# A change to a kernel

A Trainium2 kernel in raw Bass. Each change is traced through the code before it is run; then its result is given, and at the end why.

## The inputs

From the reference program:

~~~python
D_MODEL = 1024
BATCH = 1
SEQ = 128
DEPTH = 2
DEC_BATCH = 1
DEC_SEQ = 256
PAST_LEN = 128
GRID_W = 64
CHUNK = 128
Q_BLOCK = 128
EPS = 1e-6
ALPHA = (2 * DEPTH) ** 0.25
BETA = (8 * DEPTH) ** -0.25
W_A = D_MODEL // 2
DK_A = 64
DV_A = 64
H_A = W_A // DV_A
HD_B = 64
H_B = (D_MODEL // 2) // HD_B
KV_B = H_B // 4
ROPE_THETA = 10000.0
D_INNER = 2 * D_MODEL
HD_C = 64
H_C = D_INNER // HD_C
NG_C = 4
HPG_C = H_C // NG_C
D_STATE = 128
CONV_W = 3
CONV_CH = D_INNER + 2 * NG_C * D_STATE
D_FF = 2816
N_EXPERTS = 8
TOP_K = 2
D_FF_E = 1408
MIX_SIZES = (W_A, W_A, W_A, W_A, 4 * H_A, H_B * HD_B, KV_B * HD_B, KV_B * HD_B)
SSD_SIZES = (D_INNER, CONV_CH, 2 * H_C)
kernel_name = 'hybrid_mlstm_gqa_ssd_moe_diffusion_step'
~~~

The reference program's inputs, by name, type and shape:

~~~text
x_prompt: float32 [1, 128, 1024]
x_sample: float32 [1, 256, 1024]
cache_k_l0: float32 [1, 128, 2, 64]
cache_v_l0: float32 [1, 128, 2, 64]
state_mlstm_c_l0: float32 [1, 2, 8, 64, 64]
state_mlstm_n_l0: float32 [1, 2, 8, 64]
state_mlstm_m_l0: float32 [1, 2, 8]
state_ssd_l1: float32 [1, 2, 32, 64, 128]
c: float32 [1, 1024]
c_ctx: float32 [1024]
ada_w_l0: float32 [1024, 6144]
ada_b_l0: float32 [6144]
mix_w_in_l0: float32 [1024, 2848]
mlstm_gate_b_l0: float32 [4, 8]
mlstm_norm_g_l0: float32 [512]
q_norm_g_l0: float32 [64]
k_norm_g_l0: float32 [64]
mix_w_out_l0: float32 [1024, 1024]
ln1_g_l0: float32 [1024]
ln1_b_l0: float32 [1024]
ln2_g_l0: float32 [1024]
ln2_b_l0: float32 [1024]
ffn_w1_l0: float32 [1024, 2816]
ffn_w3_l0: float32 [1024, 2816]
ffn_w2_l0: float32 [2816, 1024]
ada_w_l1: float32 [1024, 6144]
ada_b_l1: float32 [6144]
ssd_w_in_l1: float32 [1024, 5184]
ssd_conv_w_l1: float32 [3, 3072]
ssd_conv_b_l1: float32 [3072]
ssd_dt_bias_l1: float32 [2, 32]
ssd_a_log_l1: float32 [2, 32]
ssd_d_l1: float32 [32]
ssd_norm_g_l1: float32 [2048]
ssd_w_out_l1: float32 [2048, 1024]
ln1_g_l1: float32 [1024]
ln1_b_l1: float32 [1024]
ln2_g_l1: float32 [1024]
ln2_b_l1: float32 [1024]
router_w_l1: float32 [1024, 8]
router_b_l1: float32 [8]
moe_w1_l1: float32 [8, 1024, 1408]
moe_w3_l1: float32 [8, 1024, 1408]
moe_w2_l1: float32 [8, 1408, 1024]
~~~

## The kernel

This version passes the check below. Parts that the changes do not touch are left out, as marked.

~~~python
from collections import namedtuple
from contextlib import ExitStack
import numpy as np
import concourse.bass as bass
from concourse import mybir
F32 = mybir.dt.float32
BF16 = mybir.dt.bfloat16
F32R = mybir.dt.float32r
I32 = mybir.dt.int32
ALU = mybir.AluOpType
ACT = mybir.ActivationFunctionType
X = mybir.AxisListType.X
P = 128
# ... lines 14 to 17 left out
C = T // P
# ... lines 19 to 67 left out
CI = {}
_at = 0
for _n, _w in (("ident", 128), ("ropec", 128), ("ropes", 128),
# ... lines 71 to 101 left out
def build(nc, i, o):
    ctx = ExitStack()
    with ctx:
# ... lines 105 to 131 left out
        ps = ctx.enter_context(nc.psum_tensor("ps", [P, 8, 512], F32))
        ident = cons[:, CI["ident"][0]:CI["ident"][1]]
# ... lines 134 to 160 left out
        tokk = wa.take(C * 512).rearrange("p (c n) -> p c n", c=C)
# ... lines 162 to 164 left out
        qkr = qkr_flat.rearrange("p (c n) -> p c n", c=C)
# ... lines 166 to 170 left out
        kaT = wa.take(4 * P)
# ... lines 172 to 179 left out
        sa.at = 0
        pexp = sa.take(2 * 896).rearrange("p (b n) -> p b n", b=2)
        pexpT = sa.take(2 * 896).rearrange("p (b n) -> p b n", b=2)
        sa.at = 0
        kw = sa.take(4 * 512).rearrange("p (u h d) -> p u h d", u=4, h=HA)
        sa.at = 0
# ... lines 186 to 219 left out
        hsq = qkr.rearrange("p c n -> p (c n)")[:, 0:HA * C * HD].rearrange("p (h c d) -> p h c d", h=HA, c=C)
# ... lines 221 to 232 left out
        fh.at = 2 * D
# ... lines 234 to 250 left out
        conv_end, wb.at = wb.at, conv_at
# ... lines 252 to 255 left out
        wb.at = conv_end
# ... lines 257 to 288 left out
        ra.at = 0
# ... lines 290 to 389 left out
        def S(name):
            name = SECOND[name][0] if name in SECOND else name
            if name not in sems:
                sems[name] = ctx.enter_context(nc.semaphore(name))
            return sems[name]
# ... lines 395 to 417 left out
            def done(self, ins, sem, count):
                ins.then_inc(sem, 1)
                self.eng.wait_ge(sem, count)
# ... lines 421 to 518 left out
        def _(gp):
# ... lines 520 to 537 left out
            gp.dma_start(kaT[:, P:2 * P], i["cache_kT"]).then_inc(S("misc_in"), 16)
# ... lines 539 to 710 left out
        def _(act):
# ... lines 712 to 768 left out
            for h in range(H_ATT):
# ... lines 770 to 782 left out
                if h in (1, 3):
                    n = h // 2
                    tokens_out(3 + n, lambda c: tokk[:, c, n * 256:(n + 1) * 256])
# ... lines 786 to 788 left out
            for c in range(C):
                act.wait_ge(S("tr_mm"), ADA_PE + c + 1)
# ... lines 791 to 1243 left out
        def _(v):
# ... lines 1245 to 1375 left out
            twins = ident.rearrange("p (e w h) -> p e w h", e=2, w=2)
            step(V.tensor_tensor(sel2[:, :].rearrange("p (e h) -> p e h", e=2), twins[:, :, 0, :], twins[:, :, 1, :],
                                 ALU.add))
            step.done(V.tensor_copy(identb16[:, :], ident), S("b16_ready"), 1)
            v.wait_ge(S("cond_ready"), 1)
            ada_first()
            v.wait_ge(S("tr_mm"), ADA_PE)
            modulations(0, 0, 2 * KB, 1)
            v.wait_ge(S("x_in"), 16)
            modulate(0, 0, 0)
            step(V.memset(vaug[:, :, :, HD:VA], 1.0))
            ada_rest(4)
            v.wait_ge(S("soft_log"), 1)
            step(V.scalar_tensor_tensor(glf, ps[:, 7, 0:T], 0.0, gtmp, ALU.min, ALU.subtract))
            def lanes(e):
                return slice(2 * HC * e, 2 * HC * (e + 1))
            def run(ap, e, c):
                if e == 0:
                    return ap[lanes(0), c * P:(c + 1) * P]
                return ap[lanes(1), (c + 1) * P - 1:(c * P - 1 if c else None):-1]
            def remainders(dst, src, sign):
                step(V.tensor_scalar(dst, src, sign, None, ALU.mult))
                for r in (slice(HC, 2 * HC), slice(3 * HC, P)):
                    step(V.scalar_tensor_tensor(dst[r, :], src[r, :], sign, dst[r, :].bitcast(F32),
                                                ALU.mult, ALU.subtract))
            for e in range(2):
                for c in range(C):
                    step(V.tensor_tensor_scan(run(gb1, e, c), onesf[lanes(e), :], run(glf, e, c), 0.0,
                                              ALU.mult, ALU.add))
            step(V.tensor_tensor(gli, ps[:, 6, 0:T], gb1, ALU.subtract))
            def running_max(e, c, initial):
                step(V.tensor_tensor_scan(run(gmax, e, c), run(gli, e, c), run(gli, e, c), initial,
                                          ALU.max, ALU.max))
                last = c * P + (P - 1 if e == 0 else 0)
                step(V.tensor_copy(mlast[lanes(e), c:c + 1], gmax[lanes(e), last:last + 1]))
                step(V.tensor_tensor(mnew[lanes(e), c:c + 1], mlast[lanes(e), c:c + 1], gb1[lanes(e), last:last + 1],
                                     ALU.add))
            step(V.memset(mprev, 0.0))
            v.wait_ge(S("misc_in"), 16 * 7)
            for e in range(2):
                running_max(e, 0, 0.0)
                first, second = (1, 2) if e == 0 else (2, 1)
                step(V.tensor_copy(mprev[lanes(e), first:first + 1], mrow[lanes(e), :]))
                running_max(e, first, mrow[lanes(e), :])
                step(V.tensor_copy(mprev[lanes(e), second:second + 1], mnew[lanes(e), first:first + 1]))
                running_max(e, second, mnew[lanes(e), first:first + 1])
            remainders(maxhl, gmax, -1.0)
            def chunks(ap):
                return ap.rearrange("p (c t) -> p c t", c=C)
            step(V.tensor_tensor(chunks(rows[:, 0, :]), chunks(gmax), wide(mprev, 2, P), ALU.subtract))
            step(V.tensor_tensor(rows[:, 1, :], gmax, gb1, ALU.add))
            step(V.tensor_tensor(chunks(rows[:, 2, :]), chunks(gli), wide(mlast, 2, P), ALU.subtract))
            step.done(V.tensor_tensor(decay, mprev, mlast, ALU.subtract), S("exp_in"), 1)
            ada_rest(2)
            v.wait_ge(S("qk_moments"), 1)
            sq30 = rope1.rearrange("p c (h d) -> p (c h) d", d=HD)
            qk = toka[:, :, 0:640]
            step.done(V.tensor_reduce(rstat, sq30, X, ALU.add), S("qk_var"), 1)
            v.wait_ge(S("qk_moments"), 2)
            step(V.reciprocal(rstat, rstat2))
            for c in range(C):
                qc = toka[:, c, 0:640].rearrange("p (h d) -> p h d", d=HD)
                step(V.tensor_tensor(qc, qc, wide(rstat[:, 10 * c:10 * c + 10], 2, HD), ALU.mult))
            step(V.tensor_tensor(qk, qk, wide(qkg, 1, C), ALU.mult))
            step(V.tensor_copy(knew_v, toka[:, 0, KA:KA + P]))
            def paired(ap):
                return ap.rearrange("p (j w d) -> p w j d", w=2, d=HD)
            def plain(ap):
                return ap.rearrange("p (w j d) -> p w j d", w=2, d=HD)
            step(V.tensor_copy(paired(qkr[:, 0, 0:512]), plain(toka[:, 0, 0:512])))
            step(V.tensor_copy(qkr[:, 0, 512:640], toka[:, 0, 512:640]))
            for c in (1, 2):
                cosr = con("ropec")[:, (c - 1) * HD:c * HD]
                sinr = con("ropes")[:, (c - 1) * HD:c * HD].rearrange("p (a b f) -> p a b f", a=2, b=2)
                step(V.tensor_tensor(rope1[:, c, :].rearrange("p (h d) -> p h d", d=HD),
                                     toka[:, c, 0:640].rearrange("p (h d) -> p h d", d=HD),
                                     wide(cosr, 1, 10), ALU.mult))
                x4 = toka[:, c, 0:640].rearrange("p (h a b f) -> p h a b f", a=2, b=2, f=16)
                y4 = rope2[:, c, :].rearrange("p (h a b f) -> p h a b f", a=2, b=2, f=16)
                for b in range(2):
                    step(V.tensor_tensor(y4[:, :, :, b, :], x4[:, :, :, 1 - b, :],
                                         wide(sinr[:, :, b, :], 1, 10), ALU.mult))
                step(V.tensor_tensor(paired(qkr[:, c, 0:512]), plain(rope1[:, c, 0:512]),
                                     plain(rope2[:, c, 0:512]), ALU.add))
                k = V.tensor_tensor(qkr[:, c, 512:640], rope1[:, c, 512:640], rope2[:, c, 512:640], ALU.add)
                if c == 1:
                    step(k)
            step.done(k, S("qk_ready"), 1)
            for c in range(C):
                v.wait_ge(S("qkT_mm"), c + 1)
                step(V.tensor_copy(qaT[:, :, c * P:(c + 1) * P], ps[:, c, :].rearrange("p (j t) -> p j t", j=4)))
            v.wait_ge(S("qkT_mm"), 4)
            step(V.tensor_copy(kaT[:, 0:P], ps[:, 5, 0:P]))
            step.done(V.tensor_copy(kaT[:, 2 * P:4 * P], ps[:, 5, 2 * P:4 * P]), S("qkT_ready"), 1)
            def att_max(h):
                a = h % 2
                v.wait_ge(S("att_mm"), h + 1)
                if h >= 2:
                    v.wait_ge(S("exp_ready"), 3 * (h - 1))
                src = (ps[:, 0, 384:512], ps[:, 0, 0:384], ps[:, 1, 0:384])
                for u in range(3):
                    step(V.tensor_reduce(negmax[:, a, u:u + 1], src[u], X, ALU.max))
                step.done(V.tensor_scalar_mul(negmax[:, a, :], negmax[:, a, :], -SCALE), S("max_ready"), h + 1)
            att_max(0)
            for h in range(H_ATT):
                v.wait_ge(S("attT_mm"), h + 1)
                if h >= 2:
                    v.wait_ge(S("pv_mm"), h - 1)
                step.done(V.tensor_copy(pexpT[:, h % 2, 0:512], ps[:, 2, :]), S("attT_dve"), h + 1)
                if h + 1 < H_ATT:
                    att_max(h + 1)
                ada_rest(1)
                v.wait_ge(S("pv_mm"), h + 1)
                step(V.reciprocal(rrec[:, h, :], rsum[:, h, :]))
                step.done(V.tensor_tensor(hcat_att[:, :, h * HD:(h + 1) * HD],
                                          ps[:, 4, 0:C * HD].rearrange("p (c d) -> p c d", c=C),
                                          wide(rrec[:, h, :], 2, HD), ALU.mult), S("att_ready"), h + 1)
                ada_rest(1)
            v.wait_ge(S("cols_mm"), 1)
            blocks12 = ps[:, 5:8, :].rearrange("p a b -> p (a b)").rearrange("p (q c e x) -> p q c e x", q=4, c=C, e=2)
            for q in range(4):
                k = V.tensor_copy(cols[:, q, :, :].rearrange("p (e c) h -> p c e h", e=2), blocks12[:, q, :, :, 0:HA])
                if q < 3:
                    step(k)
            step.done(k, S("cols_ready"), 1)
            UNITS = ((0, 0), (0, 1), (1, 0), (2, 1))
            v.wait_ge(S("tok_free"), 5)
            for u, (c, e) in enumerate(UNITS):
                step.done(V.tensor_tensor(kw[:, u, :, :], tokk[:, c, :].rearrange("p (h d) -> p h d", d=HD),
                                          wide(cols[:, 3, 3 * e + c, :], 2, HD), ALU.mult), S("kw_ready"), u + 1)
            for e, c in ((0, 1), (1, 2)):
                step.done(V.tensor_scalar(dspread[lanes(e), :], con("pm")[lanes(e), :], decay[lanes(e), c:c + 1], None,
                                          ALU.mult), S("dspread_ready"), e + 1)
            v.wait_ge(S("dcol_mm"), 1)
            step.done(V.tensor_copy(dcol, ps[:, 4, 400:408].rearrange("p (e j) -> p e j", e=2)), S("dspread_ready"), 3)
            for u, (c, e) in enumerate(UNITS):
                if u >= 2:
                    step(V.tensor_tensor(cst[:, 1, e, :, :], cst[:, 0, e, :, :], wide(dcol[:, e, :], 2, VA),
                                         ALU.mult))
                v.wait_ge(S("state_mm"), u + 1)
                for n in range(2):
                    part = ps[:, 1 + 2 * (u % 2) + n, 0:4 * VA].rearrange("p (j w v) -> p j w v", j=2, w=2)
                    for w in range(2):
                        r = slice(HD * w, HD * w + HD)
                        j2 = slice(2 * n, 2 * n + 2)
                        if u < 2:
                            k = V.tensor_copy(cnew[r, e, j2, :], part[r, :, w, :])
                        else:
                            k = V.tensor_tensor(cst[r, 1, e, j2, :], part[r, :, w, :], cst[r, 1, e, j2, :], ALU.add)
                        if (n, w) != (1, 1):
                            step(k)
                step.done(k, S("state_ready"), u + 1)
            den3 = den.rearrange("p (h u) -> p h u", h=HA)
            den2u = den2.rearrange("p (h u) -> p u h", h=HA)
            numf = num.rearrange("p h u v -> p (h u) v")[:, :, 0:HD]
            hf = hsum.rearrange("p h c d -> p (h c) d")
            hm = hmean.rearrange("p h c -> p (h c)")
            hv = hvar.rearrange("p h c -> p (h c)")
            hsqf = hsq.rearrange("p h c d -> p (h c) d")
            def pair_scaled(a):
                hs, us = slice(2 * a, 2 * a + 2), slice(12 * a, 12 * a + 12)
                step(V.tensor_copy(den3[:, hs, :], num[:, hs, :, HD]))
                step(V.scalar_tensor_tensor(den2[:, us], den[:, us], -1.0, den[:, us], ALU.mult, ALU.max))
                step(V.tensor_tensor(den2u[:, :, hs], den2u[:, :, hs], cols[:, 2, :, hs], ALU.max))
                step(V.reciprocal(den[:, us], den2[:, us]))
                step(V.tensor_tensor(numf[:, us, :], numf[:, us, :], wide(den[:, us], 2, HD), ALU.mult))
            def pair_mean(a):
                hs, cs = slice(2 * a, 2 * a + 2), slice(6 * a, 6 * a + 6)
                step(V.tensor_tensor(hsum[:, hs], num[:, hs, 0:3, 0:HD], num[:, hs, 3:6, 0:HD], ALU.add))
                step(V.tensor_reduce(hm[:, cs], hf[:, cs, :], X, ALU.add))
                step(V.tensor_scalar_mul(hm[:, cs], hm[:, cs], 1.0 / HD))
            def half_centered(a):
                cs = slice(12 * a, 12 * a + 12)
                step.done(V.tensor_tensor(hf[:, cs, :], hf[:, cs, :], wide(hm[:, cs], 2, HD), ALU.subtract),
                          S("h_moments"), a + 1)
            for h in range(HA):
                for e in range(2):
# ... lines 1553 to 2267 left out
        def _(pe):
# ... lines 2269 to 2279 left out
            def ada_turn(t):
                pe.wait_ge(S("cact_ready"), t + 2)
                for j in range(2):
                    m = M.transpose(ps[:, 5, 4 * t + 2 * j:4 * t + 2 * j + 2], adarow[:, t % 2, j * P:(j + 1) * P],
                                    ident[0:2, 0:2])
                m.then_inc(S("tr_mm"), 1)
# ... lines 2286 to 2289 left out
            def moments(ln, *blocks):
                for b in blocks:
                    first = b == (0 if SUMMED[ln] == 0 else SUMMED[3] if ln == 3 else KB - 2)
                    last = ln < 3 and b == KB - 1
                    pe.wait_ge(S("dev_ready"), DEV * ln + b + 2)
                    m = M.matmul(ps[:, 6, 0:T], onesm[:, :], zT[:, b, :], start=first, stop=last)
                    if last:
                        m.then_inc(S("mean_mm"), 1)
                    pe.wait_ge(S("sq_ready"), (KB + 2) * ln + b + 1)
                    m = M.matmul(ps[:, 7, 0:T], onesm[:, :], sqT[:, b, :], start=first, stop=last)
                    if last:
                        m.then_inc(S("var_mm"), 1)
            def kept_warm(bank, n):
                for _ in range(n):
                    M.matmul(ps[:, bank, 0:T], onesm[:, :], cons[:, 0:T], start=True, stop=True)
            def sums(ln):
                pe.wait_ge(S("ax_ready"), ax_count(ln, "summed", 1))
                M.matmul(ps[:, 6, 0:T], onesm[:, :], dsums[ln], start=False, stop=False)
                M.matmul(ps[:, 7, 0:T], onesm[:, :], sqT[:, 0, :], start=False, stop=False)
            def after_block(ln, b, first):
                if b == first:
                    first_mean(ln)
                elif SUMMED[ln] and b == KB - 1:
                    moments(ln, KB - 2)
                    sums(ln)
                    moments(ln, KB - 1)
                elif not SUMMED[ln] and b > first:
                    moments(ln, *(range(b) if b == first + 1 else (b - 1,)))
                    if b == KB - 1:
                        moments(ln, b)
            pe.wait_ge(S("cact_ready"), 1)
            for t in range(ADA_PE):
                ada_rows(t)
                if t:
                    ada_turn(t - 1)
            ada_turn(ADA_PE - 1)
            pe.wait_ge(*tile_ready(FIRST["gate"]))
            w = slot(FIRST["gate"] % RING)
            for k in range(KB):
                pe.wait_ge(S("u_ready"), k + 1)
                m = M.matmul(ps[0:32, 2, 0:T], w[:, k * 32:(k + 1) * 32], uT[:, k, :], start=k == 0, stop=k == KB - 1)
            m.then_inc(S("gate_mm"), 1)
            def proj(t, part):
                g = FIRST["toka"] + t if t < 3 else FIRST["tokb"] + t - 3
                bank = 3 * (t % 2) if t < 3 else 5
                if part == 0:
                    pe.wait_ge(*tile_ready(g))
                    if t >= 2:
                        pe.wait_ge(S("tok_free"), 1 if t == 2 else t)
                for n in range(6 * part, 6 * part + 6):
                    c, k = n // KB, n % KB
                    m = M.matmul(ps[:, bank + c, 0:256], uT[:, k, c * P:(c + 1) * P],
                                 slot(g % RING)[:, k * 256:(k + 1) * 256], start=k == 0, stop=k == KB - 1)
                if part == 3:
                    m.then_inc(S("tok_mm"), 1)
            for t in range(3):
                for part in range(4):
                    proj(t, part)
                    if (t, part) == (0, 1):
                        pe.wait_ge(S("gates_moved"), 1)
                        for n in range(2):
                            m = M.matmul(ps[:, 6 + n, 0:T], con("spread", 32)[:, n * P:(n + 1) * P], gates32,
                                         start=True, stop=True)
                        m.then_inc(S("gate_mm"), 1)
            for j in range(4):
                g = FIRST["qm"] + j // 2
                pe.wait_ge(*tile_ready(g))
                if j == 0:
                    pe.wait_ge(S("tok_free"), 2)
                if j >= 2:
                    pe.wait_ge(S("qm_ready"), j - 1)
                for k in range(KB):
                    c0 = k * 256 + (j % 2) * P
                    m = M.matmul(ps[:, 3 + j % 2, 0:T], slot(g % RING)[:, c0:c0 + P], uT[:, k, :],
                                 start=k == 0, stop=k == KB - 1)
                m.then_inc(S("qm_mm"), 1)
            pe.wait_ge(S("tok_free"), 3)
            pe.wait_ge(S("qk_ready"), 1)
            for c in range(C):
                for j in range(4):
                    m = M.transpose(ps[:, c, j * P:(j + 1) * P], qkr[:, c, j * P:(j + 1) * P], ident)
                m.then_inc(S("qkT_mm"), 1)
# ... lines 2372 to 2378 stand in the diff
                j = h % 4
                r = slice(HD * (h // 4), HD * (h // 4) + HD)
                if h:
                    pe.wait_ge(S("exp_ready"), 3 * h)
                M.matmul(ps[:, 0, 384:512], qaT[r, j, 0:P], kaT[r, 0:P], start=True, stop=True)
                M.matmul(ps[:, 0, 0:384], qaT[r, j, P:2 * P], kaT[r, P:4 * P], start=True, stop=True)
                M.matmul(ps[:, 1, 0:384], qaT[r, j, 2 * P:3 * P], kaT[r, P:4 * P],
                         start=True, stop=True).then_inc(S("att_mm"), 1)
            def turn(h):
                pe.wait_ge(S("exp_ready"), 3 * h + 3)
                if h >= 1:
                    pe.wait_ge(S("attT_dve"), h)
                    pe.wait_ge(S("attT_act"), h)
                for n in range(7):
                    m = M.transpose(ps[:, 2 + n // 4, (n % 4) * P:(n % 4 + 1) * P],
                                    pexp[:, h % 2, n * P:(n + 1) * P], ident)
                m.then_inc(S("attT_mm"), 1)
            def values(h):
                pe.wait_ge(S("attT_dve"), h + 1)
                pe.wait_ge(S("attT_act"), h + 1)
                if h:
                    pe.wait_ge(S("att_ready"), h)
                kv = (h // 4) * HD
                out = ps[:, 4, 0:C * HD]
                keys = (vcache[:, kv:kv + HD], toka[:, 1, VAT + kv:VAT + kv + HD], toka[:, 2, VAT + kv:VAT + kv + HD])
                M.matmul(out[:, 0:HD], pexpT[:, h % 2, 0:P], toka[:, 0, VAT + kv:VAT + kv + HD], start=True, stop=True)
                for q in range(2):
                    for n in range(3):
                        c0 = P + (3 * q + n) * P
# ... lines 2408 to 2420 stand in the diff
            for n in range(12):
                q, c = n // C, n % C
# ... lines 2423 to 2432 stand in the diff
                    m = M.transpose(ps[:, bank, j * P:(j + 1) * P], src[:, c, j * P:(j + 1) * P], ident)
                m.then_inc(S("hcatT_mm"), 1)
            turn_out(hcat_att, 0, 3)
            turn_out(hcat_att, 1, 4)
            pe.wait_ge(S("kmT_ready"), 1)
            turn_out(hcat_att, 2, 0)
            pe.wait_ge(S("cols_ready"), 1)
            proj(7, 0)
            pe.wait_ge(S("kmT_ready"), 3)
            pe.wait_ge(S("hT_act"), 2)
            pe.wait_ge(S("dspread_ready"), 2)
            M.matmul(ps[:, 4, 400:408], con("selp"), dspread, start=True, stop=True).then_inc(S("dcol_mm"), 1)
            def state(u):
                c = (0, 0, 1, 2)[u]
                pe.wait_ge(S("kw_ready"), u + 1)
                if u == 1:
                    pe.wait_ge(S("dspread_ready"), 3)
                if u >= 2:
                    pe.wait_ge(S("state_ready"), u - 1)
                for j in range(4):
                    m = M.matmul(ps[:, 1 + 2 * (u % 2) + j // 2, (j % 2) * 2 * VA:(j % 2 + 1) * 2 * VA],
                                 kw[:, u, 2 * j:2 * j + 2, :].rearrange("p h d -> p (h d)"),
                                 vaug[:, c, 2 * j:2 * j + 2, :].rearrange("p h v -> p (h v)"), start=True, stop=True)
                m.then_inc(S("state_mm"), 1)
            state(0)
            state(1)
            proj(7, 1)
            state(2)
            state(3)
            pe.wait_ge(S("b16_ready"), 1)
            def pair(h):
                return slice(HD * (h % 2), HD * (h % 2) + HD)
            def mlstm_scores(h):
                r, j = pair(h), h // 2
                if h:
                    pe.wait_ge(S("pt_ready"), 2 * h)
                else:
                    pe.wait_ge(S("hT_act"), 3)
                    pe.wait_ge(S("state_ready"), 3)
                for c in range(C):
                    t = slice(c * P, (c + 1) * P)
                    m = M.matmul(ps[:, 0, t], kmT[r, j, t], qmT[r, j, t], start=True, stop=True)
                m.then_inc(S("sc_mm"), 1)
                for e in range(2):
                    if h:
                        pe.wait_ge(S("e_ready"), 2 * (h - 1) + e + 1)
                    M.matmul(ps[:, 1 + e, 0:T], sel2[:, e * HC + h:e * HC + h + 1].broadcast_to([P, P]), maxhl,
                             start=True, stop=False)
                    M.matmul(ps[:, 1 + e, 0:T], identb16[:, :], wide(maskb16[:, e, :], 1, C),
                             start=False, stop=True).then_inc(S("bc_mm"), 1)
            def mlstm_values(h):
                r, j = pair(h), h // 2
                pe.wait_ge(S("pt_ready"), 2 * h + 2)
                if h:
                    pe.wait_ge(S("num_ready"), 2 * h)
                else:
                    pe.wait_ge(S("state_ready"), 4)
                for e in range(2):
                    for c in range(C):
                        u = 3 * e + c
                        M.matmul(ps[:, 3, u * VA:(u + 1) * VA], pwt[:, h % 2, e, c * P:(c + 1) * P],
                                 vaug[:, c, h, :], start=True, stop=True)
                for e in range(2):
                    for c in (1, 2):
                        u = 2 * e + c - 1
                        which = (c - 1) if e == 0 else (2 - c)
                        m = M.matmul(ps[:, 4, u * VA:(u + 1) * VA], qmT[r, j, c * P:(c + 1) * P],
                                     cst[r, which, e, j, :], start=True, stop=True)
                m.then_inc(S("num_mm"), 1)
            def mixo(b, k0, k1):
                if k0:
                    pe.wait_ge(*tile_ready(FIRST["mixo"] + b // 2))
                w = slot((FIRST["mixo"] + b // 2) % RING)
                for k in range(k0, k1):
                    c0 = k * 2 * P + (b % 2) * P
                    m = M.matmul(ps[:, MBANK[b], 0:T], w[:, c0:c0 + P], hT0[:, k, :],
                                 start=k == KB // 2, stop=k == KB // 2 - 1)
                return m
            def turn_heads(j):
                for c in range(C):
                    m = M.transpose(ps[:, HBANK, c * P:(c + 1) * P], hcat[:, c, j * P:(j + 1) * P], ident)
                m.then_inc(S("hcatT_mm"), 1)
            mlstm_scores(0)
            proj(7, 2)
            for h in range(HA):
# ... lines 2518 to 2520 left out
                if h < 5:
                    proj(7 + (h + 3) // 4, (h + 3) % 4)
# ... lines 2523 to 2625 left out
            def turn_x(it, j):
                pe.wait_ge(S("xfeat_ready"), it * 8 + (j + 1))
                for c in range(C):
                    m = M.transpose(ps[:, 4 + j % 2, c * P:(c + 1) * P], xfeat[:, j % 2, c * P:(c + 1) * P], ident)
# ... lines 2630 to 2652 left out
            for q, src in ((0, rd), (1, rcum)):
                for c in range(C):
                    m = M.transpose(ps[:, 6 + q, c * P:(c + 1) * P], src[:, c * P:(c + 1) * P], ident)
            m.then_inc(S("ccol_mm"), 1)
            for n in range(19, 24):
# ... lines 2658 to 2660 left out
                if n == 21:
                    pe.wait_ge(S("ccol_ready"), 2)
                    for e in range(2):
                        t = (P - 1, 0)[e]
                        m = M.matmul(ps[:, 0, e * 3 * HC:(e + 1) * 3 * HC], ident[:, t:t + 1].broadcast_to([P, P]),
# ... lines 2666 to 2705 left out
            def turn_y(g):
# ... lines 2707 to 2709 left out
                for c in range(C):
                    for j in range(4):
                        m = M.transpose(ps[:, YTURN[g][c], j * P:(j + 1) * P], zg[g % 3][:, c, j * P:(j + 1) * P], ident)
# ... lines 2713 to 2764 left out
            for c in range(C):
                if c == 2:
                    pe.wait_ge(S("last_ready"), 1)
                for g in range(NG):
                    pe.wait_ge(S("bcT_ready"), g + 1)
                    m = M.transpose(ps[:, BTURN[c], g * P:(g + 1) * P], bcT[:, g, c * P:(c + 1) * P], ident)
# ... lines 2771 to 2825 left out
            for c in range(C):
                m = M.transpose(ps[:, 1, c * NE:(c + 1) * NE], lrow[:, c * P:(c + 1) * P], ident[0:NE, 0:NE])
            m.then_inc(S("route_mm"), 1)
            for c in range(C):
                for half in range(2):
                    if (c, half) == (2, 1):
                        continue
                    for j in range(4):
                        k = 4 * half + j
                        m = M.transpose(ps[:, 2 + 2 * c + half, j * P:(j + 1) * P],
                                        uT[:, k, c * P:(c + 1) * P], ident)
# ... lines 2837 to 2847 left out
            for j in range(4):
                m = M.transpose(ps[:, 2, j * P:(j + 1) * P], uT[:, 4 + j, 2 * P:3 * P], ident)
# ... lines 2850 to 2870 left out
            def expert_in(m, banks=(0, 1)):
                pe.wait_ge(S("rows_in_ready"), m + 1)
                pe.wait_ge(S("xrow_in"), m * 16)
                for n in range(2):
                    for k in range(4):
                        c0 = (4 * n + k) * P
                        e = M.transpose(ps[:, banks[n], k * P:(k + 1) * P], xrow[:, c0:c0 + P], ident)
                    e.then_inc(S("xe_mm"), 1)
            def halves_in(h, banks):
                pe.wait_ge(*since("xrow2_in", h * 16 + 16))
                for n in range(2):
                    for k in range(4):
                        c0 = (4 * n + k) * P
                        e = M.transpose(ps[:, banks[n], k * P:(k + 1) * P], xrow2[:, c0:c0 + P], ident)
# ... lines 2885 to 2891 left out
            def earlier_rows(b, first):
                for c in range(C):
                    m = M.matmul(ps[:, YBANK[b], c * P:(c + 1) * P], ytok[c][:, b * P:(b + 1) * P], ident,
# ... lines 2895 to 2943 left out
            def turn_h(x, n, need):
                pe.wait_ge(S("mh_ready"), x.m * 4 + need)
                bank = 4 + n if x.h is None else MAIN_TURN[n]
                for f in range(4 * n, min(4 * n + 4, FEB)):
                    e = M.transpose(ps[:, bank, (f % 4) * P:(f % 4 + 1) * P], he[:, f * P:(f + 1) * P], ident)
                e.then_inc(S("mhT_mm"), 1)
            def turn_halves(x, n, need):
                pe.wait_ge(*since("ph_ready", x.h * 4 + need))
                for f in range(4 * n, min(4 * n + 4, FEB)):
                    e = M.transpose(ps[:, HALF_TURN[n], (f % 4) * P:(f % 4 + 1) * P], he2[:, f * P:(f + 1) * P], ident)
# ... lines 2954 to 3073 left out
def constants():
# ... lines 3075 to 3077 left out
    put("ident", np.eye(P, dtype=np.float32))
# ... lines 3079 to 3096 left out
    at = 2 * HA * (a // (2 * HC)) + h
# ... lines 3098 to 3176 left out
~~~

## The check

Each version is built for the chip and then run in the instruction-level simulator with its race detector on. The run must end, and the outputs must be finite and agree with the reference within bounds. A version can fail by a data race, a semaphore race, a deadlock, NaN or inf, wrong values, a read of memory that it has not written, or a refusal by the build. The simulator fills memory that was never written with NaN and refuses most reads of bytes that still belong to an earlier tile. The race detector takes semaphore waits and drains, with what follows from them, as order. Queue order serves between TensorE's matmuls and transposes, except in the row-tile case below; on another engine it does not order a compute instruction's write after an earlier compute instruction's read, whatever the distance. It also counts as data races, when nothing orders them, two engines on one PSUM bank and 32-partition quadrant, reads included; two matmuls from different row tiles of one tiling mode into one bank and quadrant; and two Pool instructions in which different Q7 cores both read or both write the same 16 partitions, the cores being counted from each operand's start partition. A wait on an engine's compute instruction covers its earlier compute instructions. Most reads of SBUF or PSUM bytes last written under another tensor's name are refused, padding included.

## Change 1, to the kernel above

~~~diff
--- before.py
+++ after.py
@@ -2372,7 +2372,6 @@
             for c, at in ((0, 0), (1, 2), (2, 3)):
                 m = M.transpose(ps[:, 5, at * P:(at + 1) * P], qkr[:, c, 512:640], ident)
             m.then_inc(S("qkT_mm"), 1)
-            pe.wait_ge(S("qkT_ready"), 1)
             pe.wait_ge(S("qm_ready"), 4)
             pe.wait_ge(S("misc_in"), 16 * 7)
             def scores(h):
@@ -2408,13 +2407,24 @@
                         m = M.matmul(out[:, (q + 1) * HD:(q + 2) * HD], pexpT[:, h % 2, c0:c0 + P], keys[n],
                                      start=n == 0, stop=n == 2)
                 m.then_inc(S("pv_mm"), 1)
+            def keys_turned(c):
+                for j in range(4):
+                    m = M.transpose(ps[:, c, j * P:(j + 1) * P], tokk[:, c, j * P:(j + 1) * P], ident)
+                m.then_inc(S("tr_mm"), 1)
+            def quarter(n):
+                proj(3 + n // 4, n % 4)
+            quarter(0)
+            pe.wait_ge(S("qkT_ready"), 1)
             scores(0)
             for h in range(H_ATT):
-                proj(3 + h // 2, 2 * (h % 2))
+                quarter(2 * h + 1)
                 turn(h)
                 if h + 1 < H_ATT:
                     scores(h + 1)
-                proj(3 + h // 2, 2 * (h % 2) + 1)
+                    quarter(2 * h + 2)
+                else:
+                    keys_turned(0)
+                    keys_turned(1)
                 values(h)
             pe.wait_ge(S("rows_ready"), 1)
             pe.wait_ge(S("tok_free"), 7)
@@ -2423,10 +2433,7 @@
                 src = gli if q == 0 else rows[:, q - 1, :]
                 m = M.transpose(ps[:, 5 + n // 4, (n % 4) * P:(n % 4 + 1) * P], src[:, c * P:(c + 1) * P], ident)
             m.then_inc(S("cols_mm"), 1)
-            for c in range(C):
-                for j in range(4):
-                    m = M.transpose(ps[:, c, j * P:(j + 1) * P], tokk[:, c, j * P:(j + 1) * P], ident)
-                m.then_inc(S("tr_mm"), 1)
+            keys_turned(2)
             pe.wait_ge(S("att_ready"), H_ATT)
             def turn_out(src, c, bank):
                 for j in range(4):
~~~

### Trace

1. The diff, hunk by hunk.
   - Hunk 1 removes `pe.wait_ge(S("qkT_ready"), 1)` right after the transposes of q and k. The waits on `qm_ready` 4 and `misc_in` 112 stay.
   - Hunk 2 adds `keys_turned(c)` (banks 0 to 2, `tr_mm`) and `quarter(n)` = `proj(3 + n // 4, n % 4)`. It issues `quarter(0)` before the re-inserted `qkT_ready` wait and shifts the other quarters. In the last trip `keys_turned(0)` and `keys_turned(1)` stand before `values(7)`.
   - Hunk 3 replaces the loop of three key turns after `cols_mm` by `keys_turned(2)`.

2. Quarter count. Old order at trip h: parts 2h and 2h+1 of sixteen, so 0 to 15. New order: 0 before the loop; trip 0 gives 1, 2; trip 3 gives 7, 8; trip 6 gives 13, 14; trip 7 gives 15. Each of the sixteen is issued once and in order. `tok_mm` gets its increments at quarters 3, 7, 11 and 15, the same four. `tr_mm` still gets three increments, in the order c = 0, 1, 2.

3. `quarter(0)` in detail. It is `proj(3, 0)`, with `bank = 3 * (t % 2) if t < 3 else 5`, so bank 5. With part 0, n runs 0 to 5 and c = n // 8 = 0. Six matmuls with `start=k == 0` at n = 0 write `ps[:, 5, 0:256]`, all 128 partitions. Its waits are `tile_ready(g)` and `tok_free` 3. The same `tok_free` 3 was already waited for before the q/k transposes, so it adds nothing here.

4. What bank 5 holds at that point. Just before, PE ran `M.transpose(ps[:, 5, at * P:(at + 1) * P], qkr[:, c, 512:640], ident)` with at = 0, 2, 3, then incremented `qkT_mm` to 4. The results lie in columns 0:128, 256:384 and 384:512. Question: who reads them, and has that reader finished before `quarter(0)`?

5. The reader is VectorE: after `v.wait_ge(S("qkT_mm"), 4)` it runs `V.tensor_copy(kaT[:, 0:P], ps[:, 5, 0:P])` and then `V.tensor_copy(kaT[:, 2 * P:4 * P], ps[:, 5, 2 * P:4 * P])`, the second incrementing `qkT_ready`. Before them come three copies of banks 0 to 2 into `qaT`. So when PE passes its last k transpose, VectorE still has at least the two bank-5 copies to do, because they need `qkT_mm` 4 first.

6. Which waits stand between the transposes and `quarter(0)` on PE? `qm_ready` 4, `misc_in` 112, `tile_ready` and `tok_free` 3.
   - `qm_ready` answers the four `qm_mm` increments, all issued before the transposes; no printed VectorE line increments it. Its producer's lines are left out, but PE's own loop already needs its first two counts.
   - `misc_in` is raised by input DMAs, such as the load of `kaT[:, P:2 * P]`.
   - `tile_ready` concerns a weight slot of the ring; its definition is left out, and its use is a weight load.
   - Nothing in the printed lines makes any of them follow the two copies. What tells PE that those copies are complete is `qkT_ready`, and PE now waits for it after `quarter(0)`.

7. Consequence. PE may write columns 0:256 of bank 5 while, or before, VectorE reads 0:128 of the same bank, and while it reads 256:512. The first pair overlaps in bytes; the second shares bank and quadrants. The Trainium skill's PSUM page says a TensorE write and a VectorE access to one bank and 32-partition quadrant at once raise a collision, whatever the columns, and that guarding must be by semaphore per bank. Queue order on PE says nothing about VectorE. In the old text the removed wait closed exactly this. If the matmul lands first, `kaT[:, 0:P]` also takes projection sums instead of keys, so the values would suffer too; the unordered pair exists on every schedule.

8. The other waits after the move. `scores(0)` writes banks 0 and 1, which `qaT` copies read, and it stands after `pe.wait_ge(S("qkT_ready"), 1)`. That wait covers VectorE's earlier copies, so `scores(0)` is ordered.

9. Could the earlier quarters deadlock? `quarter(4)` now comes in trip 1 after `scores(2)` and waits `tok_free` 4. `tokens_out(3 + n, ...)` runs on ScalarE in its trip 1 and presumably frees it. It needs `tok_mm` from quarter 3, issued at the start of trip 1, and `attT_mm` 2 from `turn(1)`, also issued before. Trip 3 with `quarter(8)` and `tok_free` 5 has the same shape. `quarter(12)` in trip 5 waits `tok_free` 6; the line that raises it is left out. `values(h)` comes after, and before its `pexpT` copy of trip h VectorE waits for `pv_mm` up to h at most, which `values(h-1)` gave. No cycle shows in the printed lines.

10. `keys_turned(0)` and `(1)` in trip 7. They write banks 0 and 1 in columns 0:512, last used by `scores(7)`. `turn(7)` waits `exp_ready` 24 first. VectorE's maxima for head 7 precede those exponentials through `max_ready`, though ScalarE's own wait is left out. Their source `tokk` is written by `tokens_out` in ScalarE's trips 1 and 3; `quarter(12)` has waited `tok_free` 6, beyond the 5 that VectorE itself asks before reading `tokk`.

11. `keys_turned(2)` writes bank 2, which VectorE reads into `pexpT`; `values(7)` waits `attT_dve` 8 first. ScalarE's copies after `tr_mm` ADA_PE + c + 1 can start earlier for c = 0 and 1, but they follow its own head loop. Where their destination lies is left out, so nothing is concluded there. New names are only Python functions; every operand is one already used, so the build has no new form to refuse.

12. Weighing. The key turns look ordered on the printed lines. The `quarter(0)` writes to bank 5 have no order against VectorE's two reads of bank 5, and this is met in the first attention stage, before any wrong output could be compared. The forecast is a data race on PSUM bank 5 between PE and VectorE, with wrong keys as a later consequence.

Verdict before the run: it fails with a data race (chance of passing: 4 in 100).

### Result

The version failed with a data race.

~~~text
PsumBankConflict: PSUM bank conflict (core 0): DVE READ(ps) and the earlier PE WRITE(ps) both use PSUM bank 5, partitions 0-31, and nothing orders them: the earlier instruction is PE instruction #172 and engine DVE is only synchronized with PE instructions through #169.
Prior Instruction I-7624 :  PE Matmult out=[dt.float32@ps_set+2560:[[4096, 128], [1, 256]]] in=[dt.float32@arena_set+6144:[[33792, 128], [1, 256]], dt.float32@uT_set+768:[[3072, 128], [1, 128]]] start_tensor_calc=False stop_tensor_calc=False tile_size=(128, 128) tile_position=(0, 0) 
Current Instruction I-4206 : DVE TensorCopy wait:S[qkT_mm]>=4 out=[dt.float32@arena_set+24728:[[33792, 128], [1, 128]]] in=[dt.float32@ps_set+2560:[[4096, 128], [1, 128]]]  update:S[dve_step]++1
~~~

## Trying a fix

Steps 6 and 7 found this fault. Instruction I-7624 is the first matmul of `quarter(0)`, writing bank 5, columns 0:256; I-4206 is the `kaT[:, 0:P]` copy. VectorE's `qkT_mm` 4 wait covers PE only through #169, and the write is #172. The `qkT_ready` wait must precede `quarter(0)`.

~~~diff
--- before.py
+++ after.py
@@ -2414,6 +2414,6 @@
             def quarter(n):
                 proj(3 + n // 4, n % 4)
+            pe.wait_ge(S("qkT_ready"), 1)
             quarter(0)
-            pe.wait_ge(S("qkT_ready"), 1)
             scores(0)
             for h in range(H_ATT):
~~~

`qkT_ready` is raised by the second bank-5 copy and covers the first, so both reads finish before `quarter(0)` writes. VectorE needs only `qkT_mm` 4 for them, already issued, so no cycle arises. The shifted quarters and early key turns stay. Two risks rest on left-out lines: who raises `tok_free` 6 before `values(5)`, and whether ScalarE's earlier key copies land on bytes that `values(7)` reads. A pass is likely. Chance of passing: 86 in 100.

The patched version passed the check.

The pass confirms that waiting for `qkT_ready` first cures the race; the patched version was not run on a chip. It gives up the overlap of `quarter(0)` with VectorE's copies and keeps the shifted quarters and early key turns. I-7624 is not "the first matmul": its `uT_set+768` means k = 2, the third. "Must precede" holds while both share bank 5. The forecast's two risks were guesses at left-out lines.

## Why change 1 failed

A semaphore raised by the transposes starts their reader and does not tell PE that the read is over. Before the change, the removed wait supplied that answer ahead of `proj(3, 0)` and every later projection into bank 5; `proj(1, ...)`, which also writes bank 5, comes before the transposes.

A chip is exposed too (not run there): the Trainium skill's PSUM page gives a hardware error for a TensorE write meeting a VectorE read on one bank and quadrant, and the overlapping columns could hand wrong keys to `kaT`.

The trace in hindsight. The forecast was right. Steps 4 to 7 decided it, and they hold. Recounted: sixteen quarters 0 to 15, `tok_free` waits 4, 5 and 6 in trips 1, 3 and 5, six matmuls with c = 0.

Step 6 was careful to claim only what the printed lines show. Steps 9 to 11 leaned on ScalarE lines left out. The patched version keeps the shifted quarters and the early `keys_turned` calls, so its pass settles those doubts for the simulator.

To carry over. When a matmul is moved ahead of a wait, list each bank and quadrant it writes and check that PE is still ordered, by a wait or by what follows from one, after every other engine's earlier use of them. The semaphore raised by the earlier TensorE write only starts its reader.
